# A change to a kernel

A Trainium2 kernel in Tile. Each change is traced through the code before it is run; then its result is given, and at the end why.

## The inputs

From the reference program:

~~~python
D_MODEL = 2048
BATCH = 1
SEQ = 256
DEPTH = 1
CHUNK = 128
SGU_GROUPS = 8
SGU_GROUP_DIM = D_MODEL // 16
SGU_WIDTH = SGU_GROUPS * SGU_GROUP_DIM
FOX_HEADS = 8
HEAD_DIM = 128
FOX_WIDTH = FOX_HEADS * HEAD_DIM
Q_BLOCK = 128
N_GROUPS = 4
EXPERTS_PER_GROUP = 8
N_EXPERTS = N_GROUPS * EXPERTS_PER_GROUP
TOP_K = 2
D_EXPERT = D_MODEL // 4
EXPERT_BLOCK = 128
EPS = 1e-6
OFF_U = 0
OFF_V = OFF_U + SGU_WIDTH
OFF_Q = OFF_V + SGU_WIDTH
OFF_K = OFF_Q + FOX_WIDTH
OFF_VA = OFF_K + FOX_WIDTH
OFF_F = OFF_VA + FOX_WIDTH
OFF_GATE = OFF_F + FOX_HEADS
IN_COLS = OFF_GATE + 2 * D_MODEL
kernel_name = 'hybrid_sgu_fox_hmoe_block'
_drawn_inputs = setup_inputs
def setup_inputs(seed: int = 0) -> dict:
    key = jax.random.key(seed)
    ks = jax.random.split(key, 24)
    f32 = jnp.float32
    nrm = lambda k, shape, s: jax.random.normal(k, shape, f32) * s
    L = DEPTH
    return {
        'x': jax.random.normal(ks[0], (BATCH, SEQ, D_MODEL), f32),
        'norm1_g': 1.0 + nrm(ks[1], (L, D_MODEL), 0.05),
        'w_in': nrm(ks[2], (L, D_MODEL, IN_COLS), D_MODEL ** -0.5),
        'b_gate': nrm(ks[3], (L, 2 * D_MODEL), 0.1),
        'b_forget': 2.0 + nrm(ks[4], (L, FOX_HEADS), 0.5),
        'sgu_ln_g': 1.0 + nrm(ks[5], (L, SGU_WIDTH), 0.05),
        'sgu_ln_b': nrm(ks[6], (L, SGU_WIDTH), 0.05),
        'w_spatial': nrm(ks[7], (L, SGU_GROUPS, CHUNK, CHUNK), CHUNK ** -0.5),
        'b_spatial': 1.0 + nrm(ks[8], (L, SGU_GROUPS, CHUNK), 0.1),
        'q_norm_g': 1.0 + nrm(ks[9], (L, HEAD_DIM), 0.05),
        'k_norm_g': 1.0 + nrm(ks[10], (L, HEAD_DIM), 0.05),
        'w_proj_sgu': nrm(ks[11], (L, SGU_WIDTH, D_MODEL), SGU_WIDTH ** -0.5),
        'w_proj_fox': nrm(ks[12], (L, FOX_WIDTH, D_MODEL), FOX_WIDTH ** -0.5),
        'w_out': nrm(ks[13], (L, D_MODEL, D_MODEL), D_MODEL ** -0.5),
        'norm2_g': 1.0 + nrm(ks[14], (L, D_MODEL), 0.05),
        'w_router_group': nrm(ks[15], (L, D_MODEL, N_GROUPS), D_MODEL ** -0.5),
        'b_router_group': nrm(ks[16], (L, N_GROUPS), 0.01),
        'w_router_expert': nrm(ks[17], (L, D_MODEL, N_EXPERTS), D_MODEL ** -0.5),
        'b_router_expert': nrm(ks[18], (L, N_EXPERTS), 0.01),
        'w_expert_gate': nrm(ks[19], (L, N_EXPERTS, D_MODEL, D_EXPERT), D_MODEL ** -0.5),
        'w_expert_up': nrm(ks[20], (L, N_EXPERTS, D_MODEL, D_EXPERT), D_MODEL ** -0.5),
        'w_expert_down': nrm(ks[21], (L, N_EXPERTS, D_EXPERT, D_MODEL), D_EXPERT ** -0.5),
    }
def setup_inputs(seed=0):
    import zlib
    import numpy as np
    out = dict(_drawn_inputs(seed))
    spreads = {}
    factors = {'sgu_ln_b': 3.322, 'b_router_group': 5.253, 'b_router_expert': 3.875, 'k_norm_g': 2.794}
    for name, (base, spread) in spreads.items():
        noise = np.random.default_rng([zlib.crc32(name.encode()), seed]).standard_normal(out[name].shape)
        drawn = base * np.exp(spread * noise) if base else spread * noise
        out[name] = __import__('jax').numpy.asarray(drawn.astype(out[name].dtype))
    for name, factor in factors.items():
        out[name] = (out[name] * factor).astype(out[name].dtype)
    return out
~~~

## The kernel

This version passes the check below. Parts that the changes do not touch are left out, as marked.

~~~python
from collections import deque
from contextlib import ExitStack
import concourse.bass as bass
import concourse.tile as tile
from concourse import mybir
from concourse._compat import with_exitstack
from concourse.masks import make_identity
F32 = mybir.dt.float32
F32R = mybir.dt.float32r
BF16 = mybir.dt.bfloat16
I32 = mybir.dt.int32
AF = mybir.ActivationFunctionType
ALU = mybir.AluOpType
AX = mybir.AxisListType
P = 128
S = 256
D = 2048
NT = 2
KT = 16
SW = 1024
NH = 8
NG = 4
EPG = 8
# ... lines 24 to 33 stand in the diff
@with_exitstack
def hybrid_block(ctx: ExitStack, tc: tile.TileContext, a, out, dbg=None):
# ... lines 36 to 47 stand in the diff
    bsT = ctile([P, NH], F32, "bsT")
    bfr = ctile([P, NH], F32, "bfr")
    ident = ctile([P, P], F32, "ident")
    identb = ctile([P, P], BF16, "identb")
    onesb = ctile([P, P], BF16, "onesb")
    triu = ctile([P, P], F32, "triu")
    striub = ctile([P, P], BF16, "striub")
    onstril = ctile([P, 2, P], F32, "onstril")
    negtri = ctile([P, P], BF16, "negtri")
    mhalf = ctile([P, NH], F32, "mhalf")
    eps_t = ctile([P, 1], F32, "eps_t")
    rstd = ctile([P, NT], F32, "rstd")
    rstd2 = ctile([P, NT], F32, "rstd2")
# ... lines 61 to 68 stand in the diff
        t = small.tile([P, NH], F32, tag="rsq", name="rsq")[:, :n]
        nc.vector.tensor_tensor(t, v, y, ALU.mult)
# ... lines 71 to 77 stand in the diff
    fr = front.enter_context(tc.tile_pool(name="ring", bufs=2))
    sp = front.enter_context(tc.tile_pool(name="split", bufs=4))
    tp = front.enter_context(tc.tile_pool(name="ftmp", bufs=1))
    zp = front.enter_context(tc.tile_pool(name="zps", bufs=4, space=PSUM))
    trp = front.enter_context(tc.tile_pool(name="trps", bufs=2, space=PSUM))
    scp = front.enter_context(tc.tile_pool(name="scps", bufs=2, space=PSUM))
    hT = [hp.tile([P, KT, S], F32R, tag=f"hT{i}", name=f"hT{i}") for i in range(2)]
    sT = [hp.tile([P, NH, S], F32R, tag=f"sT{i}", name=f"sT{i}") for i in range(2)]
    oT = [hp.tile([P, NH, S], F32R, tag=f"oT{i}", name=f"oT{i}") for i in range(2)]
    used = {"ring": 0, "split": 0}
    wide = [True]
    def ring():
        used["ring"] += 1
        pool = ex if wide[0] and used["ring"] % 3 == 0 else fr
        return pool.tile([P, 8, 512], F32, tag="w", name="w")
    def split_tiles():
        used["split"] += 1
        pool, bufs = (ex, 2 // PER) if wide[0] and used["split"] % (6 // PER) >= 4 // PER else (sp, 4 // PER)
        return [pool.tile([P, PER * 512], F32R, tag=t, name=t, bufs=bufs) for t in ("wh", "wl")]
    warm = small.tile([P, 1], F32, tag="warm", name="warm", bufs=1)
    nc.vector.memset(warm, 0.0)
    nc.scalar.activation(warm, warm, AF.Copy)
    nc.scalar.dma_start(g1T, a["g1T"])
    xt = ring().rearrange("p a b -> p (a b)").rearrange("p (k t) -> p k t", k=KT)
    w0 = ring()
    cuts = [0, 2, 4, 8, 16]
    steps = [slice(i, j) for i, j in zip(cuts, cuts[1:])]
    for sl in steps:
        nc.sync.dma_start(xt[:, sl], a["xT"][:, sl])
        if sl.stop <= 8:
            nc.sync.dma_start(w0[:, sl], a["w_in"][0][:, sl])
    nc.gpsimd.memset(mhalf, -0.5)
    nc.gpsimd.memset(eps_t, EPS)
    make_identity(nc, ident)
    nc.gpsimd.memset(onesb, 1.0)
    nc.gpsimd.memset(onstril, 1.0)
    def affine(o, i, op, cm, pat, fill):
        nc.gpsimd.affine_select(out=o, in_=i, compare_op=op, fill=fill, base=0,
                                pattern=[[pat, P]], channel_multiplier=cm)
    affine(triu, onstril[:, 0], ALU.is_ge, -1, 1, 0.0)
    affine(onstril[:, 1], onstril[:, 1], ALU.is_gt, 1, -1, 0.0)
    affine(striub, onesb, ALU.is_gt, -1, 1, 0.0)
    nc.gpsimd.memset(negtri, 0.0)
    affine(negtri, negtri, ALU.is_ge, 1, -1, NEG)
    nc.gpsimd.tensor_copy(identb, ident)
    ii = small.tile([P, CAP], I32, tag="ii", name="ii", bufs=1)
    nc.gpsimd.iota(ii, pattern=[[1, CAP]], base=1, channel_multiplier=0)
    nc.gpsimd.tensor_copy(iota1, ii)
    nc.vector.tensor_tensor(low, iota1[:, 0:EPG].unsqueeze(1).to_broadcast([P, EPG, EPG]),
                            iota1[:, 0:EPG].unsqueeze(2).to_broadcast([P, EPG, EPG]), ALU.is_lt)
    nc.vector.tensor_scalar(desc, iota1[:, 0:EPG], -1.0, float(EPG + 1), ALU.mult, ALU.add)
    for kt in range(KT):
        nc.scalar.activation(hT[0][:, kt], xt[:, kt], AF.Copy, scale=g1T[:, kt:kt + 1])
        nc.vector.scalar_tensor_tensor(hT[1][:, kt], xt[:, kt], g1T[:, kt:kt + 1], hT[0][:, kt].bitcast(F32),
                                       ALU.mult, ALU.subtract)
    side = deque()
    def tick(n):
        while n > 0 and side:
            try:
                next(side[0])
# ... lines 138 to 140 left out
    def flush():
        while side:
            tick(1)
    def product(halves, lhs, first=None, width=512, rate=1, hook=None):
        z = [zp.tile([P, 512], F32, tag="z", name="z")[:, :width] for _ in range(NT)]
# ... lines 146 to 148 left out
        for src, kt0 in halves:
            if first is None or c:
                w = ring()[:, :, :width]
                cut = 4 if first is not None else 8
                for i in range(0, 8, cut):
                    nc.sync.dma_start(w[:, i:i + cut], src[:, i:i + cut])
            else:
                w = first
            for j in range(0, 8, per):
                wv = w[:, j:j + per]
                wh, wl = (t.rearrange("p (a b) -> p a b", a=per) for t in split_tiles())
                nc.scalar.activation(wh, wv, AF.Copy)
                nc.vector.tensor_tensor(wl, wv, wh.bitcast(F32), ALU.subtract)
                for i in range(per):
                    kt = kt0 + j + i
                    for tb in range(NT):
                        hi = lhs[0][:, kt, tb * P:(tb + 1) * P]
                        lo = lhs[1][:, kt, tb * P:(tb + 1) * P]
# ... lines 167 to 170 left out
                    if hook is not None:
# ... lines 172 to 174 left out
    def z_chunk(c, first=None, rate=1, hook=None):
        src = a["w_in"][c]
        return product([(src[:, 0:8], 0), (src[:, 8:16], 8)], hT, first, rate=rate, hook=hook)
    def tr_tile():
        return trp.tile([P, 4, P], F32, tag="tr", name="ps")
    def zt_tile():
        return tp.tile([P, 512], F32, tag="zt", name="zt", bufs=4)
    def evac_act(zz, dst, func, c0):
        for tb in range(NT):
            nc.scalar.activation(dst[:, tb, c0:c0 + 512], zz[tb], func, scale=rstd[:, tb:tb + 1])
            yield
    def split_out(dst, idx, ps):
        nc.scalar.activation(dst[0][idx], ps, AF.Copy)
        nc.vector.tensor_tensor(dst[1][idx], ps, dst[0][idx].bitcast(F32), ALU.subtract)
    T = ExitStack()
    tpool = T.enter_context(tc.tile_pool(name="tpool", bufs=1))
# ... lines 191 to 194 left out
    nc.sync.dma_start(x1, a["x"])
    lng = tpool.tile([P, 2, SW], F32, tag="t3", name="lng")
    wf = ex.tile([P, 512], F32, tag="bg", name="wf", bufs=2)[:, :KT * NH].rearrange("p (a b) -> p a b", a=KT)
# ... lines 198 to 205 left out
    def first_side():
        for tb in range(NT):
            nc.scalar.activation(v_sb.rearrange("p a b -> p (a b)"), x1[:, tb], AF.Square, accum_out=ss[:, tb, 0:1])
            yield
        sv = small.tile([P, NT], F32, tag="sv", name="sv")
# ... lines 211 to 215 left out
        for tb in range(NT):
# ... lines 217 to 235 left out
    def sgu_side(z3):
        yield from evac_act(z3, u_sb, AF.Gelu_apprx_tanh, 512)
        for g in range(NH):
            sl = slice(g * P, (g + 1) * P)
            s_ps = scp.tile([P, 512], F32, tag="sc", name="s_ps")[:, :S].rearrange("p (a b) -> p a b", a=NT)
# ... lines 241 to 243 left out
        for tb in range(NT):
# ... lines 245 to 254 left out
        fq_ps = scp.tile([P, 512], F32, tag="sc", name="fq_ps")[:, :S]
# ... lines 256 to 265 left out
        f_ps = scp.tile([P, 512], F32, tag="sc", name="f_ps")
        for tb in range(NT):
# ... lines 268 to 271 left out
        for tb in range(NT):
# ... lines 273 to 282 left out
    def qk_side(zz, which, c, dst):
        for tb in range(NT):
# ... lines 285 to 306 left out
            else:
                nc.vector.tensor_scalar(d, ps, qkg[:, 1:2], None, ALU.mult)
            yield
    def attention_side(qT, kT, va):
        for h in range(NH):
            dr = tpool.tile([P, 3, P], F32, tag="dr", name="dr", bufs=1)
            nc.vector.tensor_scalar(dr[:, 0], onstril[:, 1], lf[:, 0, h:h + 1], None, ALU.mult)
            nc.vector.tensor_scalar(dr[:, 1:3], onstril, lf[:, 1, h:h + 1], None, ALU.mult)
            sc = scp.tile([P, 512], F32, tag="sc", name="sc")
            b0, b1 = sc[:, 0:P], sc[:, P:3 * P]
            nc.tensor.matmul(b0, qT[:, h, 0:P], kT[:, h, 0:P], start=True, stop=False)
            nc.tensor.matmul(b0, triu, dr[:, 0], start=False, stop=False)
            nc.tensor.matmul(b0, identb, negtri, start=False, stop=True)
            nc.tensor.matmul(b1, qT[:, h, P:S], kT[:, h], start=True, stop=False)
            nc.tensor.matmul(b1, triu, dr[:, 1:3].rearrange("p a b -> p (a b)"), start=False, stop=False)
            nc.tensor.matmul(sc[:, P:2 * P], onstril[:, 0], dr[:, 0], start=False, stop=False)
            nc.tensor.matmul(sc[:, 2 * P:3 * P], identb, negtri, start=False, stop=True)
            yield
            mx = small.tile([P, 2], F32, tag="mx", name="mx")
# ... lines 326 to 328 left out
            yield
            pr = tpool.tile([P, 3 * P], F32, tag="pr", name="pr", bufs=2)
            sm = small.tile([P, 2], F32, tag="sm", name="sm")
            nc.scalar.activation(pr[:, 0:P], b0, AF.Exp, bias=mx[:, 0:1], accum_out=sm[:, 0:1])
            nc.scalar.activation(pr[:, P:3 * P], b1, AF.Exp, bias=mx[:, 1:2], accum_out=sm[:, 1:2])
            yield
# ... lines 335 to 337 left out
            yield
            ps = tr_tile()
            for i in range(3):
                nc.tensor.transpose(ps[:, i], pr[:, i * P:(i + 1) * P], ident)
            pT = tpool.tile([P, 3 * P], F32, tag="pT", name="pT", bufs=2)
            nc.vector.tensor_copy(pT, ps[:, 0:3].rearrange("p a b -> p (a b)"))
            yield
            ops = trp.tile([P, 512], F32, tag="tr", name="ops")[:, :S]
            hc = slice(h * P, (h + 1) * P)
            nc.tensor.matmul(ops, va[:, 0, hc], pT[:, 0:S], start=True, stop=False)
            nc.tensor.matmul(ops[:, P:S], va[:, 1, hc], pT[:, S:3 * P], start=False, stop=True)
            split_out(oT, (slice(None), h), ops)
            yield
    side.append(first_side())
    z2 = z_chunk(2, hook=load_ln)
    flush()
    side.append(evac_act(z2, u_sb, AF.Gelu_apprx_tanh, 0))
    z3 = z_chunk(3)
    load_small([(ws, "wsT"), (bsT, "bsT"), (wf, "wf"), (bfr, "b_forget"), (qkg, "qkg")])
    nc.gpsimd.affine_select(out=ws, in_=ws, compare_op=ALU.is_ge, fill=0.0, base=0,
                            pattern=[[0, NH], [1, P]], channel_multiplier=-1)
    flush()
    side.append(sgu_side(z3))
    side.append(forget_side())
    zz = z_chunk(4, rate=2)
    flush()
    qT = tpool.tile([P, NH, S], F32, tag="t1", name="qT")
    kT = tpool.tile([P, NH, S], F32, tag="t2", name="kT")
    va = tpool.tile([P, NT, SW], F32, tag="t3", name="va")
    for i in range(4):
        side.append(qk_side(zz, i // 2, i % 2, (qT, kT)[i // 2]))
        zz = z_chunk(5 + i)
        flush()
    side.append(evac_act(zz, va, AF.Copy, 0))
    zz = z_chunk(9)
    flush()
    load_small([(g2T, "g2T"), (wr, "wr"), (br, "br"), (g2p, "g2p")])
    side.append(evac_act(zz, va, AF.Copy, 512))
    side.append(attention_side(qT, kT, va))
    def gate_side(zz, w, n, t):
        bg = ex.tile([P, 512], F32, tag="bg", name="bg", bufs=2)
        c0 = w * D + n * 512
        nc.scalar.dma_start(bg, a["b_gate"][c0:c0 + 512].partition_broadcast(P))
        for tb in range(NT):
            nc.vector.scalar_tensor_tensor(t[tb], zz[tb], rstd[:, tb:tb + 1], bg, ALU.mult, ALU.add)
            yield
            nc.scalar.activation(t[tb], t[tb], AF.Tanh, scale=0.5)
            yield
    def y_side(y, t):
        for tb in range(NT):
            nc.vector.scalar_tensor_tensor(t[tb], t[tb], 1.0, y[tb], ALU.add, ALU.mult)
            yield
    def m_side(y2, t, n):
        for tb in range(NT):
            nc.vector.scalar_tensor_tensor(t[2 + tb], t[2 + tb], 1.0, y2[tb], ALU.add, ALU.mult)
            yield
            m = ex.tile([P, NT, 512], F32, tag="m", name="m")[:, tb]
            nc.vector.tensor_tensor(m, t[tb], t[2 + tb], ALU.add)
            yield
            ps = tr_tile()
            for i in range(4):
                nc.tensor.transpose(ps[:, i], m[:, i * P:(i + 1) * P], ident)
            ix = (slice(None), slice(4 * n, 4 * n + 4), slice(tb * P, (tb + 1) * P))
            nc.scalar.activation(mT[0][ix], ps, AF.Copy, scale=0.5)
            nc.vector.scalar_tensor_tensor(mT[1][ix], ps, 0.5, mT[0][ix].bitcast(F32), ALU.mult, ALU.subtract)
            yield
    mT = None
    for n in range(4):
        zs = z_chunk(10 + 2 * n, rate=1 if n else 2)
        if mT is None:
            z_first = zs
            zs = None
        else:
            flush()
            t = [zt_tile() for _ in range(4)]
            side.append(gate_side(zs, 0, n, t[0:2]))
        zf = z_chunk(11 + 2 * n, rate=1 if n else 2)
        flush()
        if mT is None:
            T.close()
            mp = front.enter_context(tc.tile_pool(name="mp", bufs=1))
            mT = [mp.tile([P, KT, S], F32R, tag=f"mT{i}", name=f"mT{i}") for i in range(2)]
            t = [zt_tile() for _ in range(4)]
            side.append(gate_side(z_first, 0, n, t[0:2]))
        side.append(gate_side(zf, 1, n, t[2:4]))
        src = a["w_proj"][n]
        y1 = product([(src[:, 0:8], 0)], sT, rate=2)
        flush()
        side.append(y_side(y1, t[0:2]))
        y2 = product([(src[:, 8:16], 0)], oT)
        flush()
        side.append(m_side(y2, t, n))
# ... lines 430 to 454 stand in the diff
        k0 = c0 // P
        for tb in range(NT):
            xs = x1[:, tb, c0:c0 + width]
            nc.vector.tensor_tensor(xs, xs, zz[tb], ALU.add)
            yield
            sq = zt_tile()[:, :width]
            nc.scalar.activation(sq, xs, AF.Square, accum_out=ss[:, tb, b:b + 1])
            ps = tr_tile()[:, :nk]
            for i in range(nk):
                nc.tensor.transpose(ps[:, i], xs[:, i * P:(i + 1) * P], ident)
            yield
            xT = zt_tile().rearrange("p (a b) -> p a b", a=4)[:, :nk]
            nc.vector.tensor_tensor(xT, ps, g2T[:, k0:k0 + nk].unsqueeze(2).to_broadcast([P, nk, P]), ALU.mult)
            yield
            for i in range(nk):
# ... lines 470 to 476 stand in the diff
        src = a["w_out"][n][:, :, o:o + width]
        def hook(c):
            if b == 0 and c == 12:
                flush()
                hps.close()
# ... lines 482 to 491 stand in the diff
    s2 = small.tile([P, NT], F32, tag="s2", name="s2")
# ... lines 493 to 499 stand in the diff
    if dbg is not None:
        nc.sync.dma_start(dbg[:, 0:2 * D], x1.rearrange("p a b -> p (a b)"))
        nc.sync.dma_start(dbg[:, 2 * D:2 * D + 72], lg.rearrange("p a b -> p (a b)"))
    pools[1] = ctx.enter_context(tc.tile_pool(name="rb", bufs=1))
    mo = ctx.enter_context(tc.tile_pool(name="moe", bufs=1))
    gup = ctx.enter_context(tc.tile_pool(name="gup", bufs=2, space=PSUM))
    trm = ctx.enter_context(tc.tile_pool(name="trm", bufs=1, space=PSUM))
# ... lines 507 to 515 stand in the diff
            for _ in range(n):
                nc.tensor.matmul(ps, onesb, onesb, start=True, stop=True)
    def rt(shape, name, dt=F32):
        return mo.tile(shape, dt, tag=name, name=name)
    def over(t, n):
        return t.unsqueeze(2).to_broadcast([P, t.shape[1], n])
    tt, ts, stt = nc.vector.tensor_tensor, nc.vector.tensor_scalar, nc.vector.scalar_tensor_tensor
    red = nc.vector.tensor_reduce
    def first_max(v, n, name):
        mx = rt([P, NT], name + "m")
        red(mx, v, AX.X, ALU.max)
        k = rt([P, NT, n], name + "k")
        tt(k, v, over(mx, n), ALU.is_equal)
        tt(k, k, desc[:, EPG - n:].unsqueeze(1).to_broadcast([P, NT, n]), ALU.mult)
        km = rt([P, NT], name + "km")
        red(km, k, AX.X, ALU.max)
        oh = rt([P, NT, n], name + "oh")
        tt(oh, k, over(km, n), ALU.is_equal)
        return mx, oh
    gl = lg[:, :, 0:NG]
    gm, goh = first_max(gl, NG, "g")
    gd = rt([P, NT, NG], "gd")
    tt(gd, gl, over(gm, NG), ALU.subtract)
    nc.scalar.activation(gd, gd, AF.Exp)
    pick = rt([P, NT, NG, EPG], "pick")
    goh4 = goh.unsqueeze(3).to_broadcast([P, NT, NG, EPG])
    tt(pick, lg[:, :, NG:].rearrange("p t (g e) -> p t g e", g=NG), goh4, ALU.mult)
    e8 = rt([P, NT, EPG], "e8")
    red(e8, pick.rearrange("p t g e -> p t e g"), AX.X, ALU.add)
    sq4 = [P, NT, EPG, EPG]
    bt = mo.tile(sq4, F32, tag="th", name="bt", bufs=2)
    be = mo.tile(sq4, F32, tag="th", name="be", bufs=2)
    ei = e8.unsqueeze(3).to_broadcast(sq4)
    ej = e8.unsqueeze(2).to_broadcast(sq4)
    tt(be, ej, ei, ALU.is_equal)
    tt(bt, ej, ei, ALU.is_gt)
    tt(be, be, low.unsqueeze(1).to_broadcast(sq4), ALU.mult)
    tt(bt, bt, be, ALU.add)
    rank = rt([P, NT, EPG], "rank")
    red(rank, bt, AX.X, ALU.add)
    oh12 = rt([P, NT, EPG], "oh12")
    ts(oh12, rank, 1.0, None, ALU.is_le)
    oo = rt([P, NT, NE], "oo")
    ob = rt([P, NT, NE], "ob", BF16)
    for o in (ob, oo):
        tt(o.rearrange("p t (g e) -> p t g e", g=NG), goh4, oh12.unsqueeze(2).to_broadcast([P, NT, NG, EPG]), ALU.mult)
    keep_warm(WARM[-2])
    c_ps = scm.tile([P, 512], F32, tag="sc", name="c_ps")
    nc.tensor.matmul(c_ps[:, 0:NE], striub, ob[:, 0], start=True, stop=True)
    nc.tensor.matmul(c_ps[:, NE:2 * NE], striub, ob[:, 1], start=True, stop=False)
    nc.tensor.matmul(c_ps[:, NE:2 * NE], onesb, ob[:, 0], start=False, stop=True)
    nc.tensor.matmul(c_ps[:, 2 * NE:3 * NE], onesb, ob[:, 0], start=True, stop=False)
    nc.tensor.matmul(c_ps[:, 2 * NE:3 * NE], onesb, ob[:, 1], start=False, stop=True)
    pos1 = rt([P, NT, NE], "pos1")
    stt(pos1, c_ps[:, 0:2 * NE].rearrange("p (t e) -> p t e", t=NT), 1.0, oo, ALU.add, ALU.mult)
    cnt = rt([P, NE], "cnt")
    gw = rt([P, NT, NE], "gw")
    keep_warm(WARM[-1])
    def gates():
        oh1 = rt([P, NT, EPG], "oh1")
        oh2 = rt([P, NT, EPG], "oh2")
        ts(oh1, rank, 0.0, None, ALU.is_equal)
        ts(oh2, rank, 1.0, None, ALU.is_equal)
        w1 = rt([P, NT], "w1")
        w2 = rt([P, NT], "w2")
        gs = rt([P, NT], "gs")
        red(gs, gd, AX.X, ALU.add)
        md = rt([P, NT, EPG], "md")
        tt(md, oh2, oh1, ALU.subtract)
        tt(md, md, e8, ALU.mult)
        red(w2, md, AX.X, ALU.add)
        nc.scalar.activation(w2, w2, AF.Exp)
        ts(w1, w2, 1.0, None, ALU.add)
        tt(w1, w1, gs, ALU.mult)
        nc.vector.reciprocal(w1, w1)
        tt(w2, w2, w1, ALU.mult)
        for tb in range(NT):
            ts(oh1[:, tb], oh1[:, tb], w1[:, tb:tb + 1], None, ALU.mult)
            stt(oh1[:, tb], oh2[:, tb], w2[:, tb:tb + 1], oh1[:, tb], ALU.mult, ALU.add)
# ... lines 595 to 631 stand in the diff
        nc.scalar.activation(t, g_ps, AF.Tanh, scale=0.5)
        stt(t, t, 1.0, g_ps, ALU.add, ALU.mult)
        stt(t, t, 0.5, u_ps, ALU.mult, ALU.mult)
        h_ps = trm.tile([P, 512], F32, tag="tr", name="h_ps")[:, :P]
        nc.tensor.transpose(h_ps, t, ident)
# ... lines 637 to 654 stand in the diff
            base = rt([P, NE], "base")
            cum = rt([P, NE], "cum")
            nc.vector.tensor_copy(cum, nb)
            for sh in (1, 2, 4, 8, 16):
                nc.vector.tensor_copy(base, cum)
                tt(cum[:, sh:], base[:, sh:], base[:, :NE - sh], ALU.add)
# ... lines 661 to 669 stand in the diff
    def overflow_block(base, cum, ix, piof):
        ind = rt([P, NE], "ind")
        t = rt([P, NE], "indt")
        ts(t, cum, ix, None, ALU.is_gt)
        stt(ind, base, ix, t, ALU.is_le, ALU.mult)
        sc1 = rt([P, 4], "sc1")
        tt(t, ind, base, ALU.mult)
        red(sc1[:, 0:1], t, AX.X, ALU.add)
        tt(t, ind, iota1, ALU.mult)
# ... lines 679 to 691 stand in the diff
                tt(t, src[:, tb], ind, ALU.mult)
                red(pv[:, tb, i:i + 1], t, AX.X, ALU.add)
# ... lines 694 to 745 stand in the diff
        for tb in range(NT):
# ... lines 747 to 768 stand in the diff
    tt(nbx, over(cnt, 7), thr.unsqueeze(1).to_broadcast([P, NE, 7]), ALU.is_gt)
    nb = rt([P, NE], "nb")
    red(nb, nbx, AX.X, ALU.add)
    nov = rt([P, 1], "nov")
# ... lines 773 to 819 stand in the diff
    c = np.ascontiguousarray
    def ktile(w):
        return w.reshape(-1, P, w.shape[1]).transpose(1, 0, 2)
    def chunks(w):
        return [ktile(w[:, i:i + 512]) for i in range(0, w.shape[1], 512)]
    x = g["x"][0]
    w = g["w_in"][0]
    order = [w[:, SW:2 * SW], w[:, 0:SW], w[:, 2 * SW:5 * SW]]
    g0 = 5 * SW + NH
    for n in range(4):
        order += [w[:, g0 + n * 512:g0 + (n + 1) * 512], w[:, g0 + D + n * 512:g0 + D + (n + 1) * 512]]
    wp = np.concatenate([g["w_proj_sgu"][0], g["w_proj_fox"][0]], axis=0)
    return {
        "x": c(x.reshape(NT, P, D).transpose(1, 0, 2)),
# ... lines 834 to 840 stand in the diff
        "b_gate": c(g["b_gate"][0]),
        "ln_g": c(g["sgu_ln_g"][0]),
        "ln_b": c(g["sgu_ln_b"][0]),
        "wsT": c(g["w_spatial"][0].transpose(2, 0, 1)),
        "bsT": c(g["b_spatial"][0].T),
        "qkg": c(np.stack([g["q_norm_g"][0], g["k_norm_g"][0]], axis=1)),
        "w_proj": c(np.stack(chunks(wp))),
# ... lines 848 to 855 stand in the diff
    import concourse.bacc as bacc
    from concourse.bass_utils import run_bass_kernel_spmd
    arrays = layout(inputs)
    nc = bacc.Bacc("TRN2", target_bir_lowering=False, num_devices=1)
    a, feed = {}, {}
    for name, v in arrays.items():
        feed[f"in_{name}_dram"] = v
        a[name] = nc.dram_tensor(f"in_{name}_dram", v.shape, mybir.dt.from_np(v.dtype), kind="ExternalInput").ap()
    o = nc.dram_tensor("out_0_dram", (S, D), F32, kind="ExternalOutput").ap()
    with tile.TileContext(nc) as tc:
        hybrid_block(tc, a, o)
    r = run_bass_kernel_spmd(nc, [feed], core_ids=[0])
    return r.results[0]["out_0_dram"].reshape(1, S, D)
~~~

## The check

Each version is built for the chip and then run in the instruction-level simulator with its race detector on. The run must end, and the outputs must be finite and agree with the reference within bounds. A version can fail by a data race, a semaphore race, a deadlock, NaN or inf, wrong values, a read of memory that it has not written, or a refusal by the build. The simulator fills memory that was never written with NaN and refuses most reads of bytes that still belong to an earlier tile. Tile gives a tile its slot at its first write; tiles of one tag take their slots in the order in which the code first writes them, while other ready work may be reordered; a deadlock over slots is found when the kernel is built.

## Change 1, to the kernel above

~~~diff
--- before.py
+++ after.py
@@ -24,10 +24,14 @@
 NE = NG * EPG
 DE = 512
 CAP = 32
+SL = 4 * CAP
 EPS = 1e-6
 PER = 1
-FINE = 3
 LAST = ((0, 512), (512, 512), (1024, 512), (1536, 256), (1792, 256))
+QW = 2048
+RING = 16
+AHEAD = 12
+FRONT = ("g1T", "g2T", "wr", "br", "qkg", "bsT", "bfr", "identb", "triu", "onstril", "negtri", "mhalf", "eps_t", "ss", "rstd")
 WARM = (20, 10, 10, 10, 0, 0, 0)
 OVER_AT = 1
 NEG = -1.0e30
@@ -36,12 +40,14 @@
     nc = tc.nc
     PSUM = bass.MemoryType.PSUM
     cp = ctx.enter_context(tc.tile_pool(name="const", bufs=1))
+    front = ExitStack()
+    fc = front.enter_context(tc.tile_pool(name="fconst", bufs=1))
     def ctile(shape, dt, name):
-        return cp.tile(shape, dt, tag=name, name=name)
+        return (fc if name in FRONT else cp).tile(shape, dt, tag=name, name=name)
     x1 = ctile([P, NT, D], F32, "x1")
     g1T = ctile([P, KT], F32, "g1T")
     g2T = ctile([P, KT], F32, "g2T")
-    g2p = ctile([P, KT], F32, "g2p")
+    g2p = ctile([P, 4, 4], F32, "g2p")
     wr = ctile([P, KT, NG + NE], F32, "wr")
     br = ctile([P, NG + NE], F32, "br")
     qkg = ctile([P, 2], F32, "qkg")
@@ -61,8 +67,9 @@
     ss = ctile([P, NT, 5], F32, "ss")
     desc = ctile([P, EPG], F32, "desc")
     iota1 = ctile([P, CAP], F32, "iota1")
+    lg = ctile([P, NT, NG + NE], F32, "lg")
     low = ctile([P, EPG, EPG], F32, "low")
-    small = ctx.enter_context(tc.tile_pool(name="small", bufs=2))
+    small = front.enter_context(tc.tile_pool(name="small", bufs=2))
     def rsqrt(y, v):
         n = v.shape[1]
         nc.gpsimd.tensor_tensor(y, v, mhalf[:, :n], ALU.pow)
@@ -71,7 +78,6 @@
         nc.vector.tensor_tensor(t, t, y, ALU.mult)
         nc.vector.tensor_scalar(t, t, -0.5, 1.5, ALU.mult, ALU.add)
         nc.vector.tensor_tensor(y, y, t, ALU.mult)
-    front = ExitStack()
     hps = ExitStack()
     hp = hps.enter_context(tc.tile_pool(name="hp", bufs=1, side="right"))
     ex = hps.enter_context(tc.tile_pool(name="ex", bufs=1, side="right"))
@@ -430,25 +436,27 @@
     pools = [None, None]
     names = ("we_g", "we_u", "we_d")
     ew, slots = [], []
-    def expert_parts(i):
-        if i < 4:
-            slots.append(pools[i // 3].tile([P, KT * DE], F32, tag=f"ew{i}", name=f"ew{i}"))
-        t = slots[i % 4]
-        src = a[names[i % 3]][i // 3 * P:(i // 3 + 1) * P]
+    last = 12 * NE - 4
+    def quarter(t):
+        if t < RING:
+            slots.append(pools[t >= AHEAD].tile([P, QW], F32, tag=f"ew{t}", name=f"ew{t}"))
+        e, m, c = t // 12, t // 4 % 3, t % 4
         ew.append(t)
-        if i == 3 * NE - 1:
-            parts = [[v.rearrange("p (j n) -> p j n", j=4)[:, :, c:c + n] for v in (t, src)] for c, n in LAST]
+        w = slots[t % RING]
+        src = a[names[m]]
+        if m < 2:
+            nc.sync.dma_start(w, src[(4 * e + c) * P:(4 * e + c + 1) * P])
+        elif t < last:
+            nc.sync.dma_start(w, src[e * P:(e + 1) * P, c * QW:(c + 1) * QW])
         else:
-            n = 2 if i < 8 else 4 if i >= 3 * NE - FINE else 1
-            w = KT * DE // n
-            parts = [[v[:, c * w:(c + 1) * w] for v in (t, src)] for c in range(n)]
-        for o, f in parts:
-            nc.sync.dma_start(o, f)
-            yield
-    def load_expert(upto):
-        while len(ew) < min(upto, 3 * NE):
-            for _ in expert_parts(len(ew)):
-                pass
+            wv = w.rearrange("p (j n) -> p j n", j=4)
+            sv = src[e * P:(e + 1) * P].rearrange("p (j n) -> p j n", j=4)
+            for c0, n in LAST:
+                if c0 // 512 == c:
+                    nc.sync.dma_start(wv[:, :, c0 % 512:c0 % 512 + n], sv[:, :, c0:c0 + n])
+    def load(upto):
+        while len(ew) < min(upto, 12 * NE):
+            quarter(len(ew))
     r_ps = [scp.tile([P, 512], F32, tag="sc", name="r_ps")[:, :NG + NE] for _ in range(NT)]
     def out_side(zz, b, c0, width):
         nk = width // P
@@ -470,7 +478,8 @@
                 kt = k0 + i
                 nc.tensor.matmul(r_ps[tb], xT[:, i], wr[:, kt], start=(kt == 0), stop=(kt == KT - 1))
             yield
-    ahead = (None for i in range(3) for _ in expert_parts(i))
+    def ahead(n):
+        load(min(len(ew) + n, AHEAD))
     blocks = [(0, 512), (512, 512), (1024, 512), (1536, 256), (1792, 256)]
     for b, (c0, width) in enumerate(blocks):
         n, o = divmod(c0, 512)
@@ -482,10 +491,10 @@
                 wide[0] = False
                 pools[0] = ctx.enter_context(tc.tile_pool(name="ra", bufs=1, side="right"))
             if b > 0 and c == 8:
-                next(ahead, None)
+                ahead(2)
         zz = product([(src[:, 0:8], 0), (src[:, 8:16], 8)], mT, width=width, hook=hook)
         if b > 0:
-            next(ahead, None)
+            ahead(2)
         flush()
         side.append(out_side(zz, b, c0, width))
     flush()
@@ -493,7 +502,6 @@
     nc.vector.tensor_reduce(s2, ss, AX.X, ALU.add)
     nc.vector.tensor_scalar(s2, s2, 1.0 / D, EPS, ALU.mult, ALU.add)
     rsqrt(rstd2, s2)
-    lg = small.tile([P, NT, 36], F32, tag="lg", name="lg", bufs=1)
     for tb in range(NT):
         nc.vector.scalar_tensor_tensor(lg[:, tb], r_ps[tb], rstd2[:, tb:tb + 1], br, ALU.mult, ALU.add)
     front.close()
@@ -507,9 +515,7 @@
     yp = ctx.enter_context(tc.tile_pool(name="yp", bufs=1, space=PSUM))
     xgp = ctx.enter_context(tc.tile_pool(name="xgp", bufs=2, space=PSUM))
     scm = ctx.enter_context(tc.tile_pool(name="scm", bufs=2, space=PSUM))
-    for _ in ahead:
-        pass
-    load_expert(4)
+    load(RING)
     def keep_warm(n):
         if n:
             ps = trm.tile([P, 512], F32, tag="tr", name="ps")[:, :P]
@@ -595,37 +601,53 @@
         tt(gw.rearrange("p t (g e) -> p t g e", g=NG), goh4, oh1.unsqueeze(2).to_broadcast([P, NT, NG, EPG]), ALU.mult)
         nc.vector.tensor_copy(cnt, c_ps[:, 2 * NE:3 * NE])
     acc = mo.tile([P, NT, D], F32, tag="acc", name="acc")
-    SL = 4 * CAP
-    def gather(q):
+    def gather(e, sel=None):
+        if sel is None:
+            sel = mo.tile([P, NT, CAP], F32, tag="sel", name="sel", bufs=2)
+            for tb in range(NT):
+                ts(sel[:, tb], iota1, pos1[:, tb, e:e + 1], rstd2[:, tb:tb + 1], ALU.is_equal, ALU.mult)
+        x_ps = xgp.tile([P, 512], F32, tag="xg", name="x_ps")
+        for tb in range(NT):
+            for c in range(4):
+                nc.tensor.matmul(x_ps[32 * c:32 * c + 32], sel[:, tb], x1[:, tb, c * 512:(c + 1) * 512],
+                                 start=(tb == 0), stop=(tb == NT - 1))
+        xg = mo.tile([P, 512], F32, tag="xg", name="xg")
+        nc.scalar.activation(xg, x_ps, AF.Copy)
+        t_ps = xgp.tile([P, 4, SL], F32, tag="xg", name="t_ps")
+        for i in range(4):
+            nc.tensor.transpose(t_ps[:, i], xg[:, i::4], ident)
+        xT = mo.tile([P, 4, 4, CAP], F32, tag="xT", name="xT", bufs=2)
+        tt(xT, t_ps.rearrange("p i (c s) -> p i c s", c=4), g2p.unsqueeze(3).to_broadcast([P, 4, 4, CAP]), ALU.mult)
+        return xT
+    def turned(eq, name):
+        gt_ps = trm.tile([P, 512], F32, tag="tr", name="gt_ps")
+        for tb in range(NT):
+            nc.tensor.transpose(gt_ps[:, tb * P:(tb + 1) * P], eq[:, tb].rearrange("p a b -> p (a b)"), ident)
+        gt = mo.tile([P, S], F32, tag="gt", name=name, bufs=2)
+        nc.vector.tensor_copy(gt, gt_ps[:, :S])
+        return gt
+    def group_gates(q):
         es = slice(4 * q, 4 * q + 4)
-        eq = mo.tile([P, NT, 4, CAP], F32, tag="eq", name="eq", bufs=2)
+        eq = mo.tile([P, NT, 4, CAP], F32, tag="eq", name="eq")
         tt(eq, pos1[:, :, es].unsqueeze(3).to_broadcast([P, NT, 4, CAP]),
            iota1.unsqueeze(1).unsqueeze(1).to_broadcast([P, NT, 4, CAP]), ALU.is_equal)
-        sel = mo.tile([P, NT, SL], F32, tag="sel", name="sel", bufs=2)
-        for tb in range(NT):
-            ts(sel[:, tb], eq[:, tb].rearrange("p a b -> p (a b)"), rstd2[:, tb:tb + 1], None, ALU.mult)
-        xT = mo.tile([P, KT, SL], F32, tag="xT", name="xT", bufs=2)
-        for k4 in range(4):
-            ps = xgp.tile([P, 4, SL], F32, tag="xg", name="ps")
+        tt(eq, eq, gw[:, :, es].unsqueeze(3).to_broadcast([P, NT, 4, CAP]), ALU.mult)
+        return turned(eq, "gt")
+    def one_gates(pos, g):
+        eq = mo.tile([P, NT, 4, CAP], F32, tag="eq", name="eq")
+        for tb in range(NT):
+            ts(eq[:, tb], iota1.unsqueeze(1).to_broadcast([P, 4, CAP]), pos(tb), g(tb), ALU.is_equal, ALU.mult)
+        return turned(eq, "gq")
+    def hidden(xT, t, piece=None):
+        ps = gup.tile([P, 512], F32, tag="gu", name="ps")[:, :P]
+        for c in range(4):
+            w = (slots[(t + c) % RING] if piece is None else piece(c)).rearrange("p (i d) -> p i d", i=4)
             for i in range(4):
-                for tb in range(NT):
-                    nc.tensor.matmul(ps[:, i], x1[:, tb, 4 * k4 + i::KT], sel[:, tb], start=(tb == 0), stop=(tb == NT - 1))
-            tt(xT[:, 4 * k4:4 * k4 + 4], ps, over(g2p[:, 4 * k4:4 * k4 + 4], SL), ALU.mult)
-        if q == 0:
-            gates()
-        tt(eq, eq, gw[:, :, es].unsqueeze(3).to_broadcast([P, NT, 4, CAP]), ALU.mult)
-        gt_ps = trm.tile([P, 512], F32, tag="tr", name="gt_ps")
-        for tb in range(NT):
-            nc.tensor.transpose(gt_ps[:, tb * P:(tb + 1) * P], eq[:, tb].rearrange("p a b -> p (a b)"), ident)
-        gt = mo.tile([P, S], F32, tag="gt", name="gt", bufs=2)
-        nc.vector.tensor_copy(gt, gt_ps[:, :S])
-        return xT, gt
-    def hidden(xT, el, wt):
-        ps = gup.tile([P, 512], F32, tag="gu", name="ps")[:, :P]
-        for kt in range(KT):
-            for j in range(4):
-                nc.tensor.matmul(ps[32 * j:32 * j + 32], xT[:, kt, el * CAP:(el + 1) * CAP], wt[:, kt, j::4],
-                                 start=(kt == 0), stop=(kt == KT - 1))
+                for j in range(4):
+                    nc.tensor.matmul(ps[32 * j:32 * j + 32], xT[:, i, c], w[:, i, j::4],
+                                     start=(c + i == 0), stop=(c + i == 6))
+            if piece is None:
+                load(t + c + 1 + RING)
         return ps
     def silu_mul(g_ps, u_ps):
         t = mo.tile([P, P], F32, tag="th", name="t", bufs=2)
@@ -637,18 +659,33 @@
         h = mo.tile([P, 4, CAP], F32, tag="h", name="h", bufs=2)
         nc.scalar.activation(h, h_ps.rearrange("p (a b) -> p a b", a=4), AF.Copy)
         return h
-    def down(h, wd, y, p0):
+    def down(h, t, y, p0):
         y_ps = yp.tile([P, 512], F32, tag="y", name="y_ps")
         for j in range(4):
+            w = slots[(t + j) % RING]
             for c in range(4):
-                nc.tensor.matmul(y_ps[32 * c:32 * c + 32], h[:, j], wd[:, j, c * 512:(c + 1) * 512],
+                nc.tensor.matmul(y_ps[32 * c:32 * c + 32], h[:, j], w[:, c * 512:(c + 1) * 512],
                                  start=(j == 0), stop=(j == 3))
+            load(t + j + 1 + RING)
         for c in range(4):
             o, i = y[p0:p0 + CAP, c * 512:(c + 1) * 512], y_ps[32 * c:32 * c + 32]
             if c % 2:
                 nc.scalar.activation(o, i, AF.Copy)
             else:
                 nc.vector.tensor_copy(o, i)
+    def columns(h, w, gq, cs):
+        n = cs.stop - cs.start
+        y_ps = gup.tile([P, 512], F32, tag="gu", name="y_ps")[:, :n]
+        for j in range(4):
+            nc.tensor.matmul(y_ps[32 * j:32 * j + 32], h[:, j], w[:, j], start=True, stop=True)
+        yl = mo.tile([P, 512], F32, tag="xT", name="yl", bufs=2)
+        m = min(n, 256)
+        for i in range(0, n, m):
+            nc.scalar.activation(yl[:, i:i + m], y_ps[:, i:i + m], AF.Copy)
+        for tb in range(NT):
+            ps = scm.tile([P, 512], F32, tag="sc", name="ps")[:, :n]
+            nc.tensor.matmul(ps, gq[:, tb * P:(tb + 1) * P], yl[:, :n], start=True, stop=True)
+            tt(acc[:, tb, cs], acc[:, tb, cs], ps, ALU.add)
     def overflow():
         n_over = nc.values_load(novi[0:1, 0:1], min_val=0, max_val=15)
         with tc.If(n_over > 0):
@@ -661,9 +698,10 @@
             tt(base, cum, nb, ALU.subtract)
             ix = rt([P, 1], "ix")
             nc.vector.memset(ix, 0.0)
-            pio = rt([P, 4], "pio", I32)
-            nc.gpsimd.iota(pio, pattern=[[1, 4]], base=0, channel_multiplier=4)
-            piof = rt([P, 4], "piof")
+            pio = rt([P, 5, 4], "pio", I32)
+            nc.gpsimd.iota(pio[:, 0], pattern=[[P, 4]], base=0, channel_multiplier=1)
+            nc.gpsimd.iota(pio[:, 1:], pattern=[[4, 4], [1, 4]], base=0, channel_multiplier=16)
+            piof = rt([P, 5, 4], "piof")
             nc.vector.tensor_copy(piof, pio)
             with tc.For_i(0, n_over, 1):
                 overflow_block(base, cum, ix, piof)
@@ -679,13 +717,13 @@
         red(sc1[:, 1:2], t, AX.X, ALU.add)
         tt(sc1[:, 2:3], ix, sc1[:, 0:1], ALU.subtract)
         ts(sc1[:, 2:3], sc1[:, 2:3], 1.0, float(CAP), ALU.add, ALU.mult)
-        ts(sc1[:, 3:4], sc1[:, 1:2], -1.0, float(4 * P), ALU.add, ALU.mult)
-        rowf = rt([P, 4], "rowf")
-        ts(rowf, piof, sc1[:, 3:4], None, ALU.add)
-        row = rt([P, 4], "row", I32)
+        rowf = rt([P, 5, 4], "rowf")
+        for sl, n in ((slice(0, 1), 4 * P), (slice(1, 5), 16 * P)):
+            ts(sc1[:, 3:4], sc1[:, 1:2], -1.0, float(n), ALU.add, ALU.mult)
+            ts(rowf[:, sl], piof[:, sl], sc1[:, 3:4], None, ALU.add)
+        row = rt([P, 5, 4], "row", I32)
         nc.vector.tensor_copy(row, rowf)
-        sel = rt([P, NT, CAP], "selo")
-        geq = rt([P, NT, CAP], "geqo")
+        sel = mo.tile([P, NT, CAP], F32, tag="sel", name="selo", bufs=2)
         pv = rt([P, NT, 2], "pv")
         for i, src in ((0, pos1), (1, gw)):
             for tb in range(NT):
@@ -694,52 +732,23 @@
         for tb in range(NT):
             ts(pv[:, tb, 0:1], pv[:, tb, 0:1], sc1[:, 2:3], None, ALU.subtract)
             ts(sel[:, tb], iota1, pv[:, tb, 0:1], rstd2[:, tb:tb + 1], ALU.is_equal, ALU.mult)
-            ts(geq[:, tb], iota1, pv[:, tb, 0:1], pv[:, tb, 1:2], ALU.is_equal, ALU.mult)
-        xo = mo.tile([P, KT, CAP], F32, tag="xo", name="xo")
-        ps = xgp.tile([P, 4, SL], F32, tag="xg", name="ps").rearrange("p a b -> p (a b)").rearrange("p (k c) -> p k c", c=CAP)
-        for kt in range(KT):
-            for tb in range(NT):
-                nc.tensor.matmul(ps[:, kt], x1[:, tb, kt::KT], sel[:, tb], start=(tb == 0), stop=(tb == NT - 1))
-        tt(xo, ps, over(g2p, CAP), ALU.mult)
-        gt_ps = trm.tile([P, 512], F32, tag="tr", name="gt_ps")
-        for tb in range(NT):
-            nc.tensor.transpose(gt_ps[0:CAP, tb * P:(tb + 1) * P], geq[:, tb], ident)
-        gt = rt([P, S], "gto")
-        nc.vector.tensor_copy(gt[0:CAP], gt_ps[0:CAP, :S])
-        wo = mo.tile([P, KT, SL], F32, tag="xT", name="wo", bufs=2).rearrange("p a b -> p (a b)")
-        def piece(name, i):
-            t = wo
-            nc.gpsimd.indirect_dma_start(
-                out=t, out_offset=None, in_=a[name].rearrange("r (i c) -> (r i) c", i=4),
-                in_offset=bass.IndirectOffsetOnAxis(ap=row[:, i:i + 1], axis=0))
-            return t
-        hs = []
-        for name in names[:2]:
-            h_ps = gup.tile([P, 512], F32, tag="gu", name="h_ps")[:, :P]
-            for i in range(4):
-                w = piece(name, i).rearrange("p (k d) -> p k d", k=4)
-                for k in range(4):
-                    kt = 4 * i + k
-                    for j in range(4):
-                        nc.tensor.matmul(h_ps[32 * j:32 * j + 32], xo[:, kt], w[:, k, j::4],
-                                         start=(kt == 0), stop=(kt == KT - 1))
-            hs.append(h_ps)
-        h = silu_mul(*hs)
-        y = mo.tile([P, D], F32, tag="y", name="yo")
-        y_ps = yp.tile([P, 512], F32, tag="y", name="y_ps")
-        for j in range(4):
-            w = piece("we_d", j)
-            for c in range(4):
-                nc.tensor.matmul(y_ps[32 * c:32 * c + 32], h[:, j], w[:, c * 512:(c + 1) * 512],
-                                 start=(j == 0), stop=(j == 3))
+        xo = gather(None, sel)
+        gq = one_gates(lambda tb: pv[:, tb, 0:1], lambda tb: pv[:, tb, 1:2])
+        wo = mo.tile([P, D], F32, tag="y", name="wo")
+        def rows(o, src, ix):
+            nc.gpsimd.indirect_dma_start(out=o, out_offset=None, in_=src,
+                                         in_offset=bass.IndirectOffsetOnAxis(ap=ix, axis=0))
+        def piece(name):
+            def f(c):
+                rows(wo, a[name], row[:, 0, c:c + 1])
+                return wo
+            return f
+        h = silu_mul(*(hidden(xo, None, piece(n)) for n in names[:2]))
         for c in range(4):
-            nc.vector.tensor_copy(y[0:CAP, c * 512:(c + 1) * 512], y_ps[32 * c:32 * c + 32])
-        for c in range(4):
-            for tb in range(NT):
-                cs = slice(c * 512, (c + 1) * 512)
-                ps = scm.tile([P, 512], F32, tag="sc", name="ps")
-                nc.tensor.matmul(ps, gt[0:CAP, tb * P:(tb + 1) * P], y[0:CAP, cs], start=True, stop=True)
-                tt(acc[:, tb, cs], acc[:, tb, cs], ps, ALU.add)
+            wv = wo.rearrange("p (j n) -> p j n", j=4)
+            for j in range(4):
+                rows(wv[:, j], a["we_d"].rearrange("r (k n) -> (r k) n", n=512), row[:, 1 + j, c:c + 1])
+            columns(h, wv, gq, slice(c * 512, (c + 1) * 512))
         ts(ix, ix, 1.0, None, ALU.add)
     def scatter(q, y, gt, c):
         cs = slice(c * 512, (c + 1) * 512)
@@ -747,22 +756,8 @@
             ps = scm.tile([P, 512], F32, tag="sc", name="ps")
             nc.tensor.matmul(ps, gt[:, tb * P:(tb + 1) * P], y[:, cs], start=True, stop=True)
             tt(acc[:, tb, cs], (x1 if q == 0 else acc)[:, tb, cs], ps, ALU.add)
-    def last_columns(h, wd, gq, yl, c0, n):
-        cs = slice(c0, c0 + n)
-        y_ps = gup.tile([P, 512], F32, tag="gu", name="y_ps")[:, :n]
-        for j in range(4):
-            nc.tensor.matmul(y_ps[32 * j:32 * j + 32], h[:, j], wd[:, j, cs], start=True, stop=True)
-        if n == 512:
-            nc.scalar.activation(yl[:, c0:c0 + n // 2], y_ps[:, :n // 2], AF.Copy)
-            nc.scalar.activation(yl[:, c0 + n // 2:c0 + n], y_ps[:, n // 2:], AF.Copy)
-        else:
-            nc.scalar.activation(yl[:, cs], y_ps, AF.Copy)
-        for tb in range(NT):
-            ps = scm.tile([P, 512], F32, tag="sc", name="ps")[:, :n]
-            nc.tensor.matmul(ps, gq[:, tb * P:(tb + 1) * P], yl[:, cs], start=True, stop=True)
-            tt(acc[:, tb, cs], acc[:, tb, cs], ps, ALU.add)
-            nc.sync.dma_start(out[tb * P:(tb + 1) * P, cs], acc[:, tb, cs])
     nxt = gather(0)
+    gates()
     thr = rt([P, 7], "thr")
     ts(thr, iota1[:, 0:7], float(CAP), None, ALU.mult)
     nbx = rt([P, NE, 7], "nbx")
@@ -773,47 +768,33 @@
     red(nov, nb, AX.X, ALU.add)
     novi = rt([P, 1], "novi", I32)
     nc.vector.tensor_copy(novi, nov)
-    for q in range(NE // 4):
-        xT, gt = nxt
-        y = mo.tile([P, D], F32, tag="y", name="y")
-        if q == NE // 4 - 1:
+    for e in range(NE):
+        q, el = divmod(e, 4)
+        xT, t = nxt, 12 * e
+        g_ps = hidden(xT, t)
+        u_ps = hidden(xT, t + 4)
+        if el == 0:
+            y = mo.tile([P, D], F32, tag="y", name="y")
+            gt = group_gates(q)
+        if e < NE - 1:
+            nxt = gather(e + 1)
+        else:
+            gq = one_gates(lambda tb: pos1[:, tb, e:e + 1], lambda tb: gw[:, tb, e:e + 1])
             nc.gpsimd.memset(y[3 * CAP:], 0.0)
-            eq = mo.tile([P, NT, 4, CAP], F32, tag="eq", name="eq", bufs=2)
-            e1 = slice(NE - 1, NE)
-            for tb in range(NT):
-                ts(eq[:, tb], iota1.unsqueeze(1).to_broadcast([P, 4, CAP]), pos1[:, tb, e1], gw[:, tb, e1],
-                   ALU.is_equal, ALU.mult)
-            gq_ps = trm.tile([P, 512], F32, tag="tr", name="gq_ps")
-            for tb in range(NT):
-                nc.tensor.transpose(gq_ps[:, tb * P:(tb + 1) * P], eq[:, tb].rearrange("p a b -> p (a b)"), ident)
-            gq = mo.tile([P, S], F32, tag="gt", name="gq", bufs=2)
-            nc.vector.tensor_copy(gq, gq_ps[:, :S])
-        for el in range(4):
-            e = 4 * q + el
-            wg, wu = (slots[(3 * e + i) % 4].rearrange("p (k d) -> p k d", k=KT) for i in range(2))
-            wd = slots[(3 * e + 2) % 4].rearrange("p (j n) -> p j n", j=4)
-            g_ps = hidden(xT, el, wg)
-            load_expert(3 * e + 5)
-            u_ps = hidden(xT, el, wu)
-            load_expert(3 * e + 6)
-            h = silu_mul(g_ps, u_ps)
-            if e < NE - 1:
-                down(h, wd, y, el * CAP)
-                load_expert(3 * e + 7)
-            if el == 1 and q + 1 < NE // 4:
-                nxt = gather(q + 1)
-            if e == NE - 1:
-                for c in range(4):
-                    scatter(q, y, gt, c)
-                yl = mo.tile([P, KT, SL], F32, tag="xT", name="yl", bufs=2).rearrange("p a b -> p (a b)")
-                for i, (c0, n) in enumerate(LAST):
-                    keep_warm(WARM[i])
-                    last_columns(h, wd, gq, yl, c0, n)
-        if q < NE // 4 - 1:
+        h = silu_mul(g_ps, u_ps)
+        if e < NE - 1:
+            down(h, t + 8, y, el * CAP)
+        if el == 3:
             for c in range(4):
                 scatter(q, y, gt, c)
-        if q == OVER_AT:
+        if e == 4 * OVER_AT + 3:
             overflow()
+    for i, (c0, n) in enumerate(LAST):
+        keep_warm(WARM[i])
+        w = slots[(last + c0 // 512) % RING].rearrange("p (j n) -> p j n", j=4)[:, :, c0 % 512:c0 % 512 + n]
+        columns(h, w, gq, slice(c0, c0 + n))
+        for tb in range(NT):
+            nc.sync.dma_start(out[tb * P:(tb + 1) * P, c0:c0 + n], acc[:, tb, c0:c0 + n])
 def layout(inputs):
     import numpy as np
     g = {k: np.asarray(v) for k, v in inputs.items()}
@@ -834,7 +815,7 @@
         "xT": c(ktile(c(x.T))),
         "g1T": c(g["norm1_g"][0].reshape(KT, P).T),
         "g2T": c(g["norm2_g"][0].reshape(KT, P).T),
-        "g2p": c(g["norm2_g"][0].reshape(P, KT)),
+        "g2p": c(g["norm2_g"][0].reshape(4, P, 4).transpose(1, 2, 0)),
         "w_in": c(np.stack([t for o in order for t in chunks(o)])),
         "wf": c(ktile(w[:, 5 * SW:5 * SW + NH])),
         "b_forget": c(g["b_forget"][0]),
@@ -848,8 +829,8 @@
         "w_out": c(np.stack(chunks(g["w_out"][0]))),
         "wr": c(ktile(np.concatenate([g["w_router_group"][0], g["w_router_expert"][0]], axis=1))),
         "br": c(np.concatenate([g["b_router_group"][0], g["b_router_expert"][0]])),
-        "we_g": c(g["w_expert_gate"][0].reshape(NE * P, KT * DE)),
-        "we_u": c(g["w_expert_up"][0].reshape(NE * P, KT * DE)),
+        "we_g": c(g["w_expert_gate"][0].reshape(NE * 4 * P, 4 * DE)),
+        "we_u": c(g["w_expert_up"][0].reshape(NE * 4 * P, 4 * DE)),
         "we_d": c(g["w_expert_down"][0].reshape(NE * P, 4 * D)),
     }
 def kernel(**inputs):
~~~

### Trace

1. Hunks in diff order.
 - Constants: `SL`, `QW=2048`, `RING=16`, `AHEAD=12`, `FRONT`; `FINE` goes.
 - Pools: a new `fconst` pool under `front`; `small` moves into `front`; `lg` moves to the constants; `g2p` becomes `[P,4,4]`.
 - Expert weights: four 32 KiB slots become sixteen 8 KiB slots, filled by `quarter`/`load`.
 - `ahead` becomes a function.
 - `gather` works per expert and transposes on TensorE. `turned`, `group_gates`, `one_gates` and `columns` are new; `hidden` and `down` refill the ring.
 - Overflow: offsets become `[P,5,4]`, and weights arrive through `wo` (tag `y`).
 - The main loop goes by expert, with a tail over `LAST`.
 - `layout`: new shapes for `g2p`, `we_g` and `we_u`.

2. Constants freed with `front`: is any read after `front.close()`? The later code names `ident`, `onesb`, `striub`, `iota1`, `desc`, `low`, `rstd2`, `lg`, `g2p` and `x1`. None is in `FRONT`. `mhalf`, `ss` and `br` have their last uses in `rsqrt(rstd2, s2)`, the `s2` reduce and the `lg` writes, all ahead of the close. `small` is last used by `s2` and `rsqrt`, also ahead of it. `lg` outlives the close because it now comes from `cp`.

3. Pool nesting. On the left: `const`, `fconst`, `small`, the front pools, then `mp`. `front.close()` unwinds all but `const`; `rb` and `moe` are opened afterwards. `ra` is on the right, opened after `hps.close()`. No left pool of `ctx` sits above a `front` pool in the printed lines, so the order is last in, first out.

4. Ring sizes: `ra` holds 12 x 8 KiB = 96 KiB, as three 32 KiB slots did; `rb` holds 4 x 8 = 32 KiB, as one did. `xT` in `moe` shrinks from 8 KiB to 2 KiB per buffer and the new `xg` adds 2 KiB, so space falls.

5. `ahead` calls: for b=1..4, one at c==8 and one after the product, so 8 calls of 2, clipped at 12. `pools[0]` exists from b==0, c==12. `load(RING)` then takes t=12..15 from `pools[1]`, which is set above it. `slots.append` runs in order t=0..15, so `slots[t % RING]` is right.

6. Ring refill. e=0, c=0: `hidden(xT, 0)` reads slot 0, then `load(17)` issues quarter 16 into slot 0. Middle, e=7: t=84, gate c=2 reads quarter 86 (slot 6), then `load(103)` issues quarter 102, 102%16=6. `down` at t+8=92, j=3 reads 95 and issues 111, 111%16=15=95%16. Each refill is traced after the matmuls that read the old quarter, and Tile orders that write after read on the same tile. At e=31 quarters 372..383 are already issued and `min(upto, 384)` stops the rest. No reader ever names a quarter not yet issued.

7. Last quarters: `last`=380. t=380+c loads `sv[:, :, c0:c0+n]` for `c0 // 512 == c`; c=3 gets both (1536,256) and (1792,256), at offsets 0 and 256. The tail reads `slots[(380 + c0 // 512) % 16]` at `c0 % 512`. All 4x512 columns are covered.

8. Index maps. `we_g` row (4e+c)*128+p, block i holds model row c*512+4p+i. `t_ps[p,i,(c s)]` comes from `xg[:, i::4]`, partition 32c+s, column 4p+i, hence the same model row. `g2p` reshaped (4,P,4) as [c,p,i] and transposed (1,2,0) gives [p,i,c], matching `xT` `[P,i,c,s]`. In `hidden`, `xT[:, i, c]` meets `w[:, i, j::4]`. Agreement.

9. Accumulation flags: is `c + i == 6` met early? With c,i in 0..3 it needs c=i=3, the last trip; `c + i == 0` is only the first. Four j groups share a bank, but each output is its own 32-partition quadrant. The Trainium skill's PSUM page says first-matmul clearing covers the bank only on the quadrants written, so the four starts do not clear one another. `x_ps` likewise has c in separate quadrants, with start at tb=0 for each. All 128 partitions and 512 columns are written before `xg` copies them.

10. PSUM banks: gup 2, trm 1, yp 1, xgp 2, scm 2 = 8, unchanged. `gather` takes `x_ps` and `t_ps`, both tag `xg`; `x_ps` is free after the `xg` copy. `g_ps` and `u_ps` fill gup until `silu_mul` reads them; `gather(e+1)` between them uses xgp only, so nothing waits round.

11. Tag `xT`, two buffers: `nxt = gather(e+1)` holds one while e uses the other. During overflow after e=7, `xT(8)` stays live. Could `xo` and four `yl` tiles deadlock? `xT(7)` is finished by `u_ps`, so `xo` takes its slot. `xo` ends with the second `hidden`, before the first `yl`; each `yl` ends with its two scatter matmuls before the next is written. Slots come from a free pool, so one free slot is enough.

12. Tag `y`, one buffer: y(1) is last read by `scatter(1, ...)` at el==3, ahead of `overflow()`, where `wo` takes it; y(2) is first written by `down` at e=8. Tag `gt`, two buffers: gt(1) is done before the overflow `gq`; at e=31 gt(7) and `gq` are both live, which fits. `eq` is one buffer, freed by its transposes.

13. `gw` readers: `gates()` now follows `gather(0)`, and its first readers, `group_gates(0)` and the `cnt` users, come after it. `c_ps` stays live in scm until then, with no scatter yet.

14. Scatter completeness: el 0..3 `down` fills rows 0..127 of `y`; for q=7 rows 96..127 are zeroed by `nc.gpsimd.memset(y[3 * CAP:], 0.0)` in SBUF, legal for GpSimd. The tail adds expert 31 through `gq`, whose four copies of the gate sum the four partial products in `y_ps`. `acc` starts from `x1` at q==0, e=3, before the overflow at e=7.

15. Overflow offsets: `row[:,0,c]` = p+128c+512e, matching `we_g`. `row[:,1+j,c]` = 16p+4j+c+2048e; `we_d` cut into 512-wide rows has (128e+p)*16+4j+c. Both agree, and the largest, 65535, is exact in fp32. `sc1[:, 3:4]` is rewritten between two `ts` on one engine, and Tile tracks that dependence. `wo` is overwritten only after its matmuls, as the same tracked tile. With `piece` given, `t=None` is never evaluated and `load` is skipped.

16. Left-out line: the body of `load_small` is not printed. `wsT`, loaded by it, has a three-dimensional layout, so the new `[P,4,4]` `g2p` is of a kind already handled.

17. Weighing: no step found a fault. The riskiest new access is the refill of a quarter slot just read; `load(t + c + 1 + RING)` after the matmuls closes it, with indices equal modulo 16. The second is tag `xT` in overflow, closed by `xo` ending before `yl`. The forecast is a pass, with remaining doubt in the loop's slot handling.

Verdict before the run: it passes the check (chance of passing: 83 in 100).

### Result

The version deadlocked.

~~~text
DeadlockException: Deadlock detected!
Tile xT_7387 (needed by I-7305, BassTileConditionalBlock from kernel.py::691) is waiting for a slot of tag 'xT' (without tag= or offset=, a tile's tag is its name) of pool 'moe' (bufs=2); only 1 of that tag's slots is held (by xT_7232), but this control-flow block can't start until as many are free as its body uses.
If the tiles on a line above must be live at the same time, raise bufs= for their tag or give some of them another tag.
  line 846, in kernel: with tile.TileContext(nc) as tc:
~~~

## Trying a fix

The message says that the overflow conditional block waits for tag `xT` of pool `moe`, which has 2 slots. The tile xT_7232 holds one, and the block cannot start until as many are free as its body uses. The held tile is what `nxt = gather(e + 1)` made at e=7; its readers, the `hidden` calls of e=8, come after `overflow()`. The body writes `xo` through `gather(None, sel)` and then `yl` four times through `columns`, all under `xT`, so its need reaches two. Step 11 counted lifetimes one by one and took one free slot as enough. The line that set this off is `yl = mo.tile(..., tag="xT", ...)`. A repair must leave `xo` as the body's only `xT` tile. More buffers could raise the body's use as well, so a separate tag for `yl` is surer.

~~~diff
--- before.py
+++ after.py
@@ -679,5 +679,5 @@
         for j in range(4):
             nc.tensor.matmul(y_ps[32 * j:32 * j + 32], h[:, j], w[:, j], start=True, stop=True)
-        yl = mo.tile([P, 512], F32, tag="xT", name="yl", bufs=2)
+        yl = mo.tile([P, 512], F32, tag="yl", name="yl", bufs=2)
         m = min(n, 256)
         for i in range(0, n, m):
~~~

The body then asks for one `xT` slot, which the finished tile of e=7 supplies, and for two `yl` slots that nothing outside holds before the tail. The new tag costs 4 KiB per partition, less than the 12 KiB that the smaller `xT` buffers gave back. The body's other shared tags of pool `moe`, `sel`, `xg`, `eq`, `gt`, `th`, `h` and `y`, are all free after e=7. A hidden fault in the rewritten overflow path is the main remaining risk. Chance of passing: 87 in 100.

The patched version passed the check.

The patched version passed; it was not run on a chip. The run confirms that separating `yl` from `xT` removes the fault, not that a third buffer would fail. The patch cures it with no added order, at 4 KiB per partition. "A repair must leave `xo` as the body's only `xT` tile" is too strong: issuing e=7's `nxt = gather(e + 1)` after `overflow()` would leave both slots free.

## Why change 1 failed

The rule that decides the case is the message's own: a control-flow block starts only when as many slots of a tag are free as its body uses. Tiles that follow one another inside the body do not by themselves reduce that count to one.

In the kernel before the change, the block took tag `xT` only for `wo`, while `xo` had a tag of its own. One free slot sufficed there while `gather(q + 1)` held the other.

On a chip. The build stops while the instructions are being ordered, so no program exists and nothing reaches a chip.

The trace in hindsight. Step 11 reached the right place and closed it wrongly: "Slots come from a free pool, so one free slot is enough." It treated the tiles in the conditional block as if each could be given its slot in turn, though it had noted that "`xT(8)` stays live".

The printed code gave what a count needs: `tc.If` around the body, tag `xT` in both `gather` and `columns`, `bufs=2`, and `nxt` held from e=7 to e=8.

Step 17 repeats the error where it says that tag `xT` is "closed by `xo` ending before `yl`". The recounts of the ring indices, the expert and overflow row offsets and the accumulation flags, in steps 6, 8, 9 and 15, hold.

To carry over. When a change gives tiles inside a control-flow block, such as a `tc.If` body, a tag shared with code outside, count the slots held across the block and the slots the body uses, and check that they fit in `bufs` together; with more than one buffer, uses one after another inside the body can still claim more than one slot.
